# Layer-0 attention: attention-output splitting and output-weight remainder splitting moved from GpSimd to the Vector engine

A Trainium2 kernel in raw Bass, reviewed for correctness before it was run.

## The reference

~~~python
import jax, jax.numpy as jnp
from jax import lax
import numpy as np
D_MODEL = 1024
BATCH = 1
SEQ = 512
DEPTH = 2
GRID_W = 64
CTX_LEN = 256
N_EVEN = (DEPTH + 1) // 2
N_ODD = DEPTH // 2
HEAD_DIM = 64
BLK = 128
POOL_WINDOWS = (2, 4, 8, 16)
POOL_GROUPS = 4
POOL_CH = D_MODEL // 2
POOL_GC = POOL_CH // POOL_GROUPS
B_HEADS = (D_MODEL // 2) // HEAD_DIM
B_KV = B_HEADS // 4
WINDOW = 128
AB_IN = POOL_CH + (B_HEADS + 2 * B_KV) * HEAD_DIM
C_HEADS = D_MODEL // HEAD_DIM
C_KV = C_HEADS // 4
C_IN = (C_HEADS + 2 * C_KV) * HEAD_DIM
D_FF = (8 * D_MODEL // 3) // 128 * 128
ROPE_BASE = 10000.0
EPS = 1e-6
NEG = -1e30
kernel_name = "hybrid_pool_window_global_convffn_dit"
def rms_norm(x, g):
    xf = x.astype(jnp.float32)
    y = xf * lax.rsqrt(jnp.mean(xf * xf, axis=-1, keepdims=True) + EPS)
    return (y * g.astype(jnp.float32)).astype(x.dtype)
def rope_tables(T):
    rows = T // GRID_W
    row = jnp.repeat(jnp.arange(rows), GRID_W).astype(jnp.float32)
    col = jnp.tile(jnp.arange(GRID_W), rows).astype(jnp.float32)
    n_freq = HEAD_DIM // 4
    freqs = ROPE_BASE ** (-jnp.arange(n_freq, dtype=jnp.float32) / n_freq)
    ang = jnp.concatenate([row[:, None] * freqs, col[:, None] * freqs], axis=-1)
    return jnp.cos(ang), jnp.sin(ang)
def apply_rope(x, cos, sin):
    half = HEAD_DIM // 2
    T = x.shape[1]
    shp = (1, T) + (1,) * (x.ndim - 3) + (half,)
    c, s = cos.reshape(shp), sin.reshape(shp)
    xf = x.astype(jnp.float32)
    x1, x2 = xf[..., :half], xf[..., half:]
    return jnp.concatenate([x1 * c - x2 * s, x2 * c + x1 * s], axis=-1).astype(x.dtype)
def attend(q, k, v, mask=None, sink=None):
    s = jnp.einsum('bqhgd,bkhd->bhgqk', q, k).astype(jnp.float32) * (HEAD_DIM ** -0.5)
    if mask is not None:
        s = jnp.where(mask, s, NEG)
    m = jnp.max(s, axis=-1, keepdims=True)
    if sink is not None:
        sk = sink.astype(jnp.float32)[None, :, :, None, None]
        m = jnp.maximum(m, sk)
    e = jnp.exp(s - m)
    den = jnp.sum(e, axis=-1, keepdims=True)
    if sink is not None:
        den = den + jnp.exp(sk - m)
    p = (e / den).astype(v.dtype)
    return jnp.einsum('bhgqk,bkhd->bqhgd', p, v)
def windowed_latent_attention(q, k, v, kc, vc, sink):
    B, T = q.shape[:2]
    nb = T // BLK
    pad = ((0, 0), (BLK, BLK), (0, 0), (0, 0))
    kp, vp = jnp.pad(k, pad), jnp.pad(v, pad)
    qi = jnp.arange(BLK)[:, None]
    ki = jnp.arange(3 * BLK)[None, :]
    ctx_ok = jnp.ones((BLK, kc.shape[1]), dtype=bool)
    def block(n):
        start = n * BLK
        qb = lax.dynamic_slice_in_dim(q, start, BLK, axis=1)
        kb = jnp.concatenate([lax.dynamic_slice_in_dim(kp, start, 3 * BLK, axis=1), kc], axis=1)
        vb = jnp.concatenate([lax.dynamic_slice_in_dim(vp, start, 3 * BLK, axis=1), vc], axis=1)
        qpos = start + qi
        kpos = start - BLK + ki
        band = (jnp.abs(qpos - kpos) <= WINDOW) & (kpos >= 0) & (kpos < T)
        mask = jnp.concatenate([band, ctx_ok], axis=1)
        return attend(qb, kb, vb, mask, sink)
    out = lax.map(block, jnp.arange(nb))
    return jnp.moveaxis(out, 0, 1).reshape(B, T, -1)
def global_latent_attention(q, k_all, v_all):
    B, T = q.shape[:2]
    nb = T // BLK
    def block(n):
        qb = lax.dynamic_slice_in_dim(q, n * BLK, BLK, axis=1)
        return attend(qb, k_all, v_all)
    out = lax.map(block, jnp.arange(nb))
    return jnp.moveaxis(out, 0, 1).reshape(B, T, -1)
def pool_mix(u, w, scale):
    B, T = u.shape[:2]
    uf = u.astype(jnp.float32)
    cs = jnp.concatenate([jnp.zeros_like(uf[:, :1]), jnp.cumsum(uf, axis=1)], axis=1)
    t = jnp.arange(T)
    means = []
    for g, win in enumerate(POOL_WINDOWS):
        lo = jnp.clip(t - win // 2, 0, T)
        hi = jnp.clip(t + win // 2, 0, T)
        cnt = (hi - lo).astype(jnp.float32)[None, :, None]
        means.append((cs[:, hi, g] - cs[:, lo, g]) / cnt)
    pooled = jnp.stack(means, axis=2)
    d = (pooled - uf).astype(u.dtype)
    y = jnp.einsum('btgc,gce->btge', d, w).reshape(B, T, POOL_CH)
    return y * scale
def split_ab(p):
    B, T = p.shape[:2]
    o = POOL_CH
    u = p[..., :o].reshape(B, T, POOL_GROUPS, POOL_GC)
    q = p[..., o:o + B_HEADS * HEAD_DIM].reshape(B, T, B_KV, B_HEADS // B_KV, HEAD_DIM)
    o += B_HEADS * HEAD_DIM
    k = p[..., o:o + B_KV * HEAD_DIM].reshape(B, T, B_KV, HEAD_DIM)
    o += B_KV * HEAD_DIM
    v = p[..., o:o + B_KV * HEAD_DIM].reshape(B, T, B_KV, HEAD_DIM)
    return u, q, k, v
def mixer_ab(h, hc, w_in, w_out, pool_w, pool_scale, sink, cos, sin, need_ctx):
    u, q, k, v = split_ab(h @ w_in)
    uc, qc, kc, vc = split_ab(hc @ w_in)
    q, k = apply_rope(q, cos, sin), apply_rope(k, cos, sin)
    a = windowed_latent_attention(q, k, v, kc, vc, sink)
    y = jnp.concatenate([pool_mix(u, pool_w, pool_scale), a], axis=-1) @ w_out
    yc = None
    if need_ctx:
        B, L = hc.shape[:2]
        ac = attend(qc, kc, vc, None, sink).reshape(B, L, -1)
        yc = jnp.concatenate([pool_mix(uc, pool_w, pool_scale), ac], axis=-1) @ w_out
    return y, yc
def split_c(p, q_g, k_g):
    B, T = p.shape[:2]
    o = C_HEADS * HEAD_DIM
    q = p[..., :o].reshape(B, T, C_KV, C_HEADS // C_KV, HEAD_DIM)
    k = p[..., o:o + C_KV * HEAD_DIM].reshape(B, T, C_KV, HEAD_DIM)
    o += C_KV * HEAD_DIM
    v = p[..., o:o + C_KV * HEAD_DIM].reshape(B, T, C_KV, HEAD_DIM)
    return rms_norm(q, q_g), rms_norm(k, k_g), v
def mixer_c(h, hc, w_qkv, w_out, q_g, k_g, cos, sin, need_ctx):
    q, k, v = split_c(h @ w_qkv, q_g, k_g)
    qc, kc, vc = split_c(hc @ w_qkv, q_g, k_g)
    q, k = apply_rope(q, cos, sin), apply_rope(k, cos, sin)
    k_all = jnp.concatenate([k, kc], axis=1)
    v_all = jnp.concatenate([v, vc], axis=1)
    y = global_latent_attention(q, k_all, v_all) @ w_out
    yc = None
    if need_ctx:
        B, L = hc.shape[:2]
        yc = attend(qc, kc, vc).reshape(B, L, -1) @ w_out
    return y, yc
def conv_ffn(h, w_up, conv_w, conv_b, w_down):
    u = h @ w_up
    up = jnp.pad(u, ((0, 0), (1, 1), (0, 0)))
    u = up[:, :-2] * conv_w[0] + up[:, 1:-1] * conv_w[1] + up[:, 2:] * conv_w[2] + conv_b
    a, b = jnp.split(u, 2, axis=-1)
    return (jax.nn.gelu(a) * b) @ w_down
def ada_params(cvec, w, b):
    return jnp.split(jax.nn.silu(cvec) @ w + b, 6, axis=-1)
def pre_mod(x, g, shift, scale):
    return rms_norm(x, g) * (1 + scale) + shift
def post_add(x, y, g, gate):
    return x + gate * rms_norm(y, g)
def setup_inputs(seed: int = 0) -> dict:
    key = jax.random.key(seed)
    ks = jax.random.split(key, 24)
    f32 = jnp.float32
    D = D_MODEL
    def nrm(k, shape, s):
        return jax.random.normal(k, shape, f32) * s
    return {
        "x": nrm(ks[0], (BATCH, SEQ, D), 1.0),
        "c": nrm(ks[1], (BATCH, D), 1.0),
        "ctx": nrm(ks[2], (BATCH, CTX_LEN, D), 1.0),
        "c_ctx": nrm(ks[3], (D,), 1.0),
        "ada_w": nrm(ks[4], (DEPTH, D, 6 * D), 0.5 * D ** -0.5),
        "ada_b": nrm(ks[5], (DEPTH, 6 * D), 0.02),
        "mix_pre_g": 1.0 + nrm(ks[6], (DEPTH, D), 0.02),
        "mix_post_g": 1.0 + nrm(ks[7], (DEPTH, D), 0.02),
        "ffn_pre_g": 1.0 + nrm(ks[8], (DEPTH, D), 0.02),
        "ffn_post_g": 1.0 + nrm(ks[9], (DEPTH, D), 0.02),
        "ab_w_in": nrm(ks[10], (N_EVEN, D, AB_IN), D ** -0.5),
        "ab_w_out": nrm(ks[11], (N_EVEN, POOL_CH + B_HEADS * HEAD_DIM, D), D ** -0.5),
        "pool_w": nrm(ks[12], (N_EVEN, POOL_GROUPS, POOL_GC, POOL_GC), POOL_GC ** -0.5),
        "pool_scale": 1.0 + nrm(ks[13], (N_EVEN, POOL_CH), 0.1),
        "sink_logit": nrm(ks[14], (N_EVEN, B_KV, B_HEADS // B_KV), 0.5),
        "c_w_qkv": nrm(ks[15], (N_ODD, D, C_IN), D ** -0.5),
        "c_w_out": nrm(ks[16], (N_ODD, C_HEADS * HEAD_DIM, D), D ** -0.5),
        "c_q_g": 1.0 + nrm(ks[17], (N_ODD, HEAD_DIM), 0.02),
        "c_k_g": 1.0 + nrm(ks[18], (N_ODD, HEAD_DIM), 0.02),
        "ffn_w_up": nrm(ks[19], (DEPTH, D, 2 * D_FF), D ** -0.5),
        "ffn_conv_w": nrm(ks[20], (DEPTH, 3, 2 * D_FF), 3 ** -0.5),
        "ffn_conv_b": nrm(ks[21], (DEPTH, 2 * D_FF), 0.02),
        "ffn_w_down": nrm(ks[22], (DEPTH, D_FF, D), D_FF ** -0.5),
    }
def reference(x, c, ctx, c_ctx, ada_w, ada_b, mix_pre_g, mix_post_g, ffn_pre_g, ffn_post_g,
              ab_w_in, ab_w_out, pool_w, pool_scale, sink_logit,
              c_w_qkv, c_w_out, c_q_g, c_k_g,
              ffn_w_up, ffn_conv_w, ffn_conv_b, ffn_w_down):
    T = x.shape[1]
    cos, sin = rope_tables(T)
    xc = ctx
    for l in range(DEPTH):
        need_ctx = l < DEPTH - 1
        sh1, sc1, g1, sh2, sc2, g2 = [m[:, None, :] for m in ada_params(c, ada_w[l], ada_b[l])]
        csh1, csc1, cg1, csh2, csc2, cg2 = ada_params(c_ctx, ada_w[l], ada_b[l])
        h = pre_mod(x, mix_pre_g[l], sh1, sc1)
        hc = pre_mod(xc, mix_pre_g[l], csh1, csc1)
        i = l // 2
        if l % 2 == 0:
            y, yc = mixer_ab(h, hc, ab_w_in[i], ab_w_out[i], pool_w[i], pool_scale[i], sink_logit[i],
                             cos, sin, need_ctx)
        else:
            y, yc = mixer_c(h, hc, c_w_qkv[i], c_w_out[i], c_q_g[i], c_k_g[i], cos, sin, need_ctx)
        x = post_add(x, y, mix_post_g[l], g1)
        f = conv_ffn(pre_mod(x, ffn_pre_g[l], sh2, sc2), ffn_w_up[l], ffn_conv_w[l], ffn_conv_b[l], ffn_w_down[l])
        x = post_add(x, f, ffn_post_g[l], g2)
        if need_ctx:
            xc = post_add(xc, yc, mix_post_g[l], cg1)
            fc = conv_ffn(pre_mod(xc, ffn_pre_g[l], csh2, csc2), ffn_w_up[l], ffn_conv_w[l], ffn_conv_b[l], ffn_w_down[l])
            xc = post_add(xc, fc, ffn_post_g[l], cg2)
    return x
_drawn_inputs = setup_inputs
def setup_inputs(seed=0):
    import zlib
    import numpy as np
    out = dict(_drawn_inputs(seed))
    spreads = {}
    factors = {'mix_pre_g': 7.853,
     'mix_post_g': 6.608,
     'ffn_pre_g': 5.258,
     'ffn_post_g': 7.096,
     'sink_logit': 8.0,
     'c_q_g': 8.0,
     'c_k_g': 8.0,
     'ffn_conv_b': 5.403}
    for name, (base, spread) in spreads.items():
        noise = np.random.default_rng([zlib.crc32(name.encode()), seed]).standard_normal(out[name].shape)
        drawn = base * np.exp(spread * noise) if base else spread * noise
        out[name] = __import__('jax').numpy.asarray(drawn.astype(out[name].dtype))
    for name, factor in factors.items():
        out[name] = (out[name] * factor).astype(out[name].dtype)
    return out
~~~

## The kernel before

This version passed the check below.

Parts that the change does not touch are left out, as marked.

~~~python
from contextlib import ExitStack
import concourse.bass as bass
from concourse import mybir
F32 = mybir.dt.float32
F32R = mybir.dt.float32r
BF16 = mybir.dt.bfloat16
ALU = mybir.AluOpType
ACT = mybir.ActivationFunctionType
AX_X = mybir.AxisListType.X
P = 128
BANK = 512
D = 1024
KC = D // P
SEQ, CTX = 512, 256
LAT_T, CTX_T = SEQ // P, CTX // P
ALL_T = LAT_T + CTX_T
TOK = SEQ + CTX
HD = 64
GROUP = 4
POOL_CH = D // 2
POOL_WINDOWS = (2, 4, 8, 16)
PAD = max(POOL_WINDOWS) // 2
UBUF = SEQ + CTX + 4 * PAD
B_HEADS, B_KV = 8, 2
C_HEADS, C_KV = 16, 4
DFF = (8 * D // 3) // 128 * 128
FT = DFF // P
EPS = 1e-6
SCALE = HD ** -0.5
STREAMS = ((0, SEQ), (SEQ, CTX))
PADDED = ((PAD, SEQ), (SEQ + 3 * PAD, CTX))
RAW = 3
UNITS = {"proj0": 12, "out0": 8, "up0": 2 * FT, "down0": 2 * FT,
         "proj1": 12, "out1": 8, "up1": 2 * FT, "down1": FT}
RINGS = {"proj": 4, "out": 4, "up": 3, "down": 3}
FIRST_UNIT = {}
# ... lines 37 to 40 left out
VEC_ROWS = 52
ADA0_PAIRS = 2 * KC
ADA0_SLOTS = 5
C_AT = 6
CONV_ROWS = 3 * 2 * FT
BIAS_ROWS = 2 * 2 * FT
PROJ = {
# ... lines 48 to 59 left out
INTERLEAVE = ("S0 S1 F E0 D0 C S2 E1 C F D1 C E2 S3 D2 C C E3 D3 F C F".split(),
              "S0 S1 F F E0 D0 C C E1 S2 C D1 C E2 S3 D2 C C E3 D3 F".split())
OUT_DONE = (4, 3)
def fill_ada():
    at = {}
    for p in range(ADA0_PAIRS):
        at.setdefault(p + 7 if p >= 12 else 4 * (p // 3) + p % 3 + 4, []).append(("A", p, 0))
    slot = max(at) + 1
    at[slot] = [("P", 0, 0)]
    for n, (half, what) in enumerate((h, w) for w in "ZU" for h in range(2)):
        at[slot + 1 + 2 * n] = [(what, half, 0)]
        at[slot + 2 + 2 * n] = [(what.lower(), half, 0)]
    return at, slot + 9
def fill_steps(l):
    if l == 0:
        at, slot = fill_ada()
        at[0], at[1] = [("M", 2, 0), ("M", 3, 0)], [("m", 2, 0), ("m", 3, 0)]
        at.setdefault(7, []).append(("H", 0, 0))
        at.setdefault(11, []).append(("H", 1, 0))
        at[slot - 8].append(("H", 2, 0))
        at[slot - 6].append(("H", 3, 0))
        for n in range(OUT_DONE[0]):
            for u in range(4):
                at.setdefault(slot + 5 * n + u, []).append(("W", n, (2 * u, 2 * u + 1)))
            at.setdefault(slot + 5 * n + 4, []).append(("Y", n, 0))
        return at
    at = {3 * u + 2: [("H", u, 0)] for u in range(4)}
    for n in range(OUT_DONE[1]):
        first = 3 * (C_KV * n + 5) + 2
        for k in range(KC):
            at.setdefault(first + k, []).append(("W", n, (k,)))
        at.setdefault(first + KC + 1, []).append(("Y", n, 0))
    return at
BEHIND = 2
PT = BEHIND + 1
def attention_steps(groups, order, fill):
    steps, turned = [], []
    slots = order.count("C")
    filled = 0
    def product():
        g, i = turned.pop(0)
        steps.append(("V", g, i))
        if i == len(groups[g][2]) - 1:
            steps.append(("O", g, 0))
    for g in range(len(groups) + 1):
        n = len(groups[g - 1][2]) if g else 0
        at = {c * slots // n: c for c in range(n)}
        slot = 0
        for token in order:
            if token == "C":
                if slot in at:
                    steps.append(("T", g - 1, at[slot]))
                    turned.append((g - 1, at[slot]))
                    if len(turned) > BEHIND:
                        product()
                slot += 1
            elif token == "F":
                steps += fill.get(filled, [])
                filled += 1
            elif g < len(groups):
                steps.append((token[0], g, int(token[1])))
    assert filled > max(fill)
    while turned:
        product()
    return steps
SCORE_W = (5 * P, 6 * P)
def key_pieces(keys):
    out = []
    for i, t in enumerate(keys):
        if out and out[-1][1] + out[-1][2] == t * P and (i * P) % BANK:
            out[-1][2] += P
        else:
            out.append([i * P, t * P, P])
    return out
def hybrid_backbone_kernel(nc, x_in, c, ctx_in, c_ctx, ada_w, ada_b, mix_pre_g, mix_post_g, ffn_pre_g,
# ... lines 135 to 138 left out
    with es:
        cursor = [(nc.sbuf_base + 63) // 64 * 64]
        def sb(name, shape, dt=F32, at=None):
            size = 2 if dt == BF16 else 4
            for s in shape[1:]:
                size *= s
            size = (size + 63) // 64 * 64
            if at is None:
                at = cursor[0]
                cursor[0] += size
# ... lines 149 to 155 left out
        hT_lo = keep("hT_lo", [P, KC, TOK], F32R)
        raw = keep("raw", [P, RAW, 1024])
        split_at = cursor[0]
        w_hi = keep("w_hi", [P, 4, 1024], F32R)
# ... lines 160 to 245 left out
        ow_end, a = sb("ow_end", [P, 2, 1024], F32R, a)
        tops.append(a)
        ada0_at = region + 4 * (B_HEADS * TOK + 2 * B_KV * TOK + 2 * ALL_T * B_KV * HD)
        ada0_w = [sb(f"ada0_w{i}", [P, D], F32, ada0_at + i * KB4)[0] for i in range(ADA0_SLOTS)]
# ... lines 250 to 264 left out
        gelu, a = sb("gelu", [P, TOK], F32, a)
        tops.append(a)
        tail_g = [sb(f"tail_g{i}", [P, 3, TOK], F32R, region + 12 * TOK * i)[0] for i in range(2)]
        last_g = [sb(f"last_g{i}", [P, SEQ], F32R, region + 4 * TOK * i)[0] for i in range(2)]
        hT_at = split_at - RAW * 4096 - 2 * KC * TOK * 4
        y0d, b = sb("y0d", [P, ALL_T, BANK], F32, hT_at)
        sqjd, b = sb("sqjd", [P, 2, BANK], F32, b)
# ... lines 272 to 275 left out
        assert b <= hT_at + 2 * KC * TOK * 4
        assert hT_at + 2 * KC * TOK * 4 + RAW * 4096 == split_at
        assert max(tops) <= nc.sbuf_usable_end, (tops, nc.sbuf_usable_end)
        ps = es.enter_context(nc.psum_tensor("ps", [P, 8, BANK], F32))
# ... lines 280 to 282 left out
        def sem(name):
            return es.enter_context(nc.semaphore(name))
# ... lines 285 to 288 left out
        store_done = sem("store_done")
        landed = [sem(f"w_landed{i}") for i in range(RAW)]
        hi_split = sem("w_hi_split")
        lo_split = sem("w_lo_split")
        used = {k: sem(f"{k}_w_used") for k in UNITS if not k.startswith("out")}
        closed = {k: sem(f"{k}_closed") for k in ("pe", "act", "dve", "pool")}
        sems = {}
        def s(name):
            if name not in sems:
                sems[name] = sem(name)
            return sems[name]
# ... lines 300 to 321 left out
        def load_unit(sp, phase, m, src, width, turn=0, per_turn=0):
            n = FIRST_UNIT[phase] + m
            if n >= RAW:
                sp.wait_ge(lo_split, turn * per_turn + (n - RAW + 1))
            sp.dma_start(raw_view(n % RAW, src, width), src).then_inc(landed[n % RAW], 16)
        def raw_view(slot, src, width):
            v = raw[:, slot, 0:width]
            return v if len(src.shape) == 2 else v.rearrange("p (k n) -> p k n", k=src.shape[1])
        def four(ap):
            return ap.rearrange("p (a n) -> p a n", a=4)
        def out_w(l, part, u, k0=0, k1=2):
            if l == 1 and u < 2:
                gap = (hT_hi, hT_lo)[u]
                return gap[:, 4 * part + 2 * k0:4 * part + 2 * k1, SEQ:TOK]
            if l == 0:
                w = (ow_end[:, part, :], ow_gate[:, part, :], ow_ada[:, part, :], ow_ada[:, 2 + part, :])[u]
            else:
                w = (None, None, ow_x[:, part, :], ow_end[:, part, :])[u]
            return w[:, k0 * BANK:k1 * BANK].rearrange("p (a n) -> p a n", n=BANK // 2)
        def out_split_hi(act, l, u):
            n = FIRST_UNIT[f"out{l}"] + u
            act.wait_ge(landed[n % RAW], 16 * (n // RAW + 1))
            if l == 0 and u >= 2:
                act.wait_ge(s("ada0_mm"), ADA0_PAIRS)
            nc.scalar.activation(out_w(l, 0, u), four(raw[:, n % RAW, :]), ACT.Copy).then_inc(hi_split, 1)
        def out_split_lo(pool, l, u):
            n = FIRST_UNIT[f"out{l}"] + u
            pool.wait_ge(hi_split, n + 1)
            nc.gpsimd.tensor_tensor(out_w(l, 1, u), four(raw[:, n % RAW, :]), out_w(l, 0, u).bitcast(F32),
                                    ALU.subtract).then_inc(lo_split, 1)
        def out_half0(pe, l, t, k, acc):
            tt = slice(t * P, (t + 1) * P)
            u, kk = divmod(k, 2)
            outp = acc.rearrange("p (a n) -> p a n", a=2)
            return mm3(outp, hT_hi[:, k, tt], hT_lo[:, k, tt], out_w(l, 0, u, kk, kk + 1), out_w(l, 1, u, kk, kk + 1),
                       k == 0, k == KC - 1)
        def query_half(c):
            u, i = divmod(c, 2)
            return 2 * (u % 2) + i, BANK * (u < 2)
        def halves(phase, m):
            return phase == "proj0" and m >= 8
        def split_to(part, phase, m, width):
            if halves(phase, m):
                slot, c0 = query_half(2 * (m - 8))
                return part[:, slot:slot + 2, c0:c0 + BANK]
            c0 = BANK if phase == "down0" and m >= 2 * FT - 3 else 0
            return part[:, unit_slot(phase, m), c0:c0 + width]
        def split_from(phase, m, width):
            v = raw[:, (FIRST_UNIT[phase] + m) % RAW, 0:width]
            return v.rearrange("p (a n) -> p a n", a=2) if halves(phase, m) else v
        def split_hi(act, phase, m, width, turn=0, per_turn=0, free=True):
            n = FIRST_UNIT[phase] + m
            act.wait_ge(landed[n % RAW], turn * (16 * per_turn // RAW) + 16 * (n // RAW + 1))
            if halves(phase, m):
                act.wait_ge(used[phase], 2 * (m - 8) + 2)
            elif free:
                ring = RINGS[phase[:-1]]
                act.wait_ge(used[phase], turn * per_turn + (m - ring + 1))
            nc.scalar.activation(split_to(w_hi, phase, m, width), split_from(phase, m, width),
                                 ACT.Copy).then_inc(hi_split, 1)
        def split_lo(pool, phase, m, width, turn=0, per_turn=0, by=nc.gpsimd):
            n = FIRST_UNIT[phase] + m
            pool.wait_ge(hi_split, turn * per_turn + (n + 1))
            by.tensor_tensor(split_to(w_lo, phase, m, width), split_from(phase, m, width),
                             split_to(w_hi, phase, m, width).bitcast(F32), ALU.subtract).then_inc(lo_split, 1)
        def wait_split(pe, phase, m, turn=0, per_turn=0):
# ... lines 388 to 420 left out
        def setup_tensor(pe):
            pe.wait_ge(rows_landed, 16 * 6)
            for n, (t, r) in enumerate(((0, VEC_ROWS), (1, CONV_ROWS), (2, CONV_ROWS), (3, BIAS_ROWS))):
                if n == 1:
                    pe.wait_ge(s("conv_landed"), 16 * 4)
                nc.tensor.transpose(bank(n, r), vecs[0:r, t, :], ident[0:r, 0:r]).then_inc(s("rows_turned"), 1)
            close(pe, "pe")
        SETUP_DVE = 5
        SETUP_DONE = 12
        def setup_vector(dve):
# ... lines 431 to 438 left out
            dve.wait_ge(s("exp_c"), 1)
            nc.vector.tensor_scalar(silu[:, 1, :], silu[:, 0, :], 1.0, None, ALU.add).then_inc(s("setup_dve"), 1)
            dve.wait_ge(s("setup_dve"), 7)
            nc.vector.reciprocal(silu[:, 0, :], silu[:, 1, :]).then_inc(s("setup_dve"), 1)
# ... lines 443 to 457 left out
        ADA_RING = 4
        START_MACS = 8
        START_RING = 4
# ... lines 461 to 524 left out
        START_BANK, START_TURNED = 6, 7
# ... lines 526 to 607 left out
        def x_normed(dve, tag, t):
            dve.wait_ge(s("norm_rms"), norm_base(tag, "rms") + 2 * t + 2)
            nc.vector.tensor_scalar(xn[:, t, :], x[:, t, :], xrms[:, t:t + 1], None, ALU.mult).then_inc(s("norm_xn"), 1)
        NORM_RING = {"mix0": 2, "mix1": 3}
        def norm_chunk(tag, k):
# ... lines 613 to 633 left out
        def late_vector(dve):
# ... lines 635 to 639 left out
            nc.vector.tensor_copy(mask_b[:, :, :], mask_f[:, :, :]).then_inc(s("late_dve"), 1)
            nc.vector.tensor_scalar(nsink[:, :], nsink[:, :], -1.0, None, ALU.mult).then_inc(s("late_dve"), 1)
            nc.vector.tensor_copy(pw_hi[:, :, :], pw[:, :, :]).then_inc(s("late_dve"), 1)
            dve.wait_ge(s("late_dve"), 4)
# ... lines 644 to 717 left out
        U_BANK = (6, 4, 0, 2)
        U_FIRST = 2
        KV_FIRST = 2
        ACC_BANKS = ((0, 1), (6, 7, 4, 5, 0, 1))
        TURN_LAG = (2, 3)
# ... lines 723 to 941 left out
        QUERY_SPLITS = {1: 8, 2: 9, ALL_T - 1: 11}
        DIFFERENCE_AFTER = (0, 2, 6, 8)
        def window_sums(pool, windows):
            for f in windows:
                pool.wait_ge(s("u_read"), 2 * f + 2)
                src, reach = ubuf[:, f, :], 1
                for step in range(f + 1):
# ... lines 949 to 957 left out
                    elif f:
                        pool.wait_ge(s("pool_d32"), 3 * f)
                    nc.gpsimd.tensor_tensor(dst[:, lo:hi], a, b, ALU.add).then_inc(s("win_sum"), 1)
                    src = dst
                    reach += max(1, 2 ** step)
        def proj_pool(pool, l, before):
# ... lines 964 to 968 left out
            for gi, (kind, _, width, nt, _) in enumerate(PROJ[l]):
                if kind == "pool":
                    nc.gpsimd.memset(ubuf[:, :, :], 0.0).then_inc(s("u_zeroed"), 1)
                    for i in range(4):
                        split_lo(pool, phase, m, unit_width(l, m))
# ... lines 974 to 987 left out
        def proj_vector(dve, l, before):
# ... lines 989 to 993 left out
            if l:
                dve.wait_ge(s("gain_landed"), 2 * 16)
                nc.vector.tensor_scalar(qk_gain[:, 0, :], qk_gain[:, 0, :], SCALE, None, ALU.mult).then_inc(s("qk_tab"), 1)
                dve.wait_ge(s("qk_tab"), 1)
                for i in range(4):
# ... lines 999 to 1002 left out
            for n, (gi, kind, t, heads, h0) in enumerate(tiles):
                W = heads * HD
# ... lines 1005 to 1083 left out
        def pool_difference(dve, f):
            acc = sums[:, f % 2, :]
            dve.wait_ge(s("win_sum"), (f + 1) * (f + 2) // 2)
            for v, (p0, w) in enumerate(PADDED):
                e = acc[:, p0:p0 + w]
                ends = e.rearrange("p (a n) -> p a n", n=PAD)[:, 0:w // PAD:w // PAD - 1, :]
# ... lines 1090 to 1107 left out
        def attn_setup(l):
            groups = attention_groups(l)
            first = [0]
            for g in groups:
                first.append(first[-1] + len(g[2]))
            return groups, attention_steps(groups, INTERLEAVE[l], fill_steps(l)), first
        mx, negm, den, rden, esink = (small[:, i, :] for i in range(5))
        def scores(l, h, width):
# ... lines 1116 to 1118 left out
        O_BANK, FILL_BANK = 6, 7
        FIRST_HALF_BANKS = ((1, FILL_BANK), (FILL_BANK,))
# ... lines 1121 to 1172 left out
            kk = slice(4 * half, 4 * half + 4)
            for v in range(2):
                nc.vector.tensor_copy(add_col[:, 1, v, kk], turned[:, ada_row(0, 3, v), :])
                op = nc.vector.scalar_tensor_tensor(out=mul_col[:, 1, v, kk], in0=turned[:, ada_row(0, 4, v), :], scalar=1.0,
                                                    in1=cols[:, 16 + 4 * half:20 + 4 * half], op0=ALU.add, op1=ALU.mult)
            op.then_inc(s("ada0_columns"), 1)
            if half:
                rows = slice(ADA0_ROW, ADA0_ROW + ADA0_ROWS)
                nc.vector.tensor_tensor(gate_rows[rows, :], gate_rows[rows, :], ada0_post[rows, :],
                                        ALU.mult).then_inc(s("gates_made0"), 1)
        def attn_tensor(pe, l, last_turn):
            groups, steps, first = attn_setup(l)
            q_t = (q0T[:, :, :], qT[:, :].rearrange("p (h n) -> p h n", h=C_HEADS))[l]
            k_t = (k0T, kT)[l]
            v_hl = (v0, v1)[l]
            per = 2 if l == 0 else 1
            per_tile = len([g for g in groups if g[1] == 0])
            for kind, g, i in steps:
                if kind in "APZUWYHzuMm":
                    if kind == "M":
                        pool_product(pe, g)
                    elif kind == "A":
                        if g == 0:
                            pe.wait_ge(s("pool_out"), 16)
                        ada0_products(pe, g)
                    elif kind == "Z":
                        ada0_fold(pe, g)
                    elif kind == "U":
                        ada0_turn(pe, g)
                    elif kind == "W":
                        for k in i:
                            if g == 0 and k % 2 == 0:
                                wait_split(pe, f"out{l}", k // 2)
                            if k == 0 and g >= len(FIRST_HALF_BANKS[l]):
                                pe.wait_ge(s(f"mixpost{l}_ysq"), g - len(FIRST_HALF_BANKS[l]) + 1)
                            if k == 0 and g == 0 and l == 0:
                                pe.wait_ge(s("ada0_columns"), 2)
# ... lines 1210 to 1214 left out
                    continue
                j, n, keys, masks = groups[g]
                if kind == "S":
                    h = 4 * g + i
                    if h >= 2:
                        pe.wait_ge(s(f"exp_done{l}"), per * (h - 2) + 1)
                    elif h == 0:
                        pe.wait_ge(s(f"turned_read{l}"), rope_plan(l)[1][ALL_T + 1])
                    else:
# ... lines 1224 to 1228 left out
                    for part in range(2):
                        for p0, k0, w in pieces:
                            mm = nc.tensor.matmul(sc[:, p0:p0 + w], lhs, k_t[:, part, j, k0:k0 + w],
                                                  start=part == 0 and p0 % BANK == 0, stop=part == 1,
                                                  skip_group_check=True)
                    for c, t in enumerate(keys):
                        if t in masks:
                            mm = nc.tensor.matmul(sc[:, c * P:(c + 1) * P], ident_b[:, :], mask_b[:, masks[t], :],
                                                  start=False, stop=True, skip_group_check=True)
                    mm.then_inc(s(f"scores{l}"), 1)
                elif kind == "T":
                    cg = first[g] + i
                    pe.wait_ge(s(f"prob_norm{l}"), 4 * g + 4)
# ... lines 1242 to 1245 left out
                                                 probs(l)[:, g % 2, h, i * P:(i + 1) * P], ident[:, :])
                    mm.then_inc(s(f"prob_turned{l}"), 1)
                elif kind == "V":
                    cg = first[g] + i
                    pe.wait_ge(s(f"pT_lo{l}"), cg + 1)
                    if i == 0 and g:
                        pe.wait_ge(s(f"o_read{l}"), 2 * g)
                        pe.wait_ge(s(f"o_sum{l}"), 2 * g)
                    vt = v_hl[:, keys[i], j, :, :].rearrange("p a d -> p (a d)")
                    nc.tensor.matmul(bank(O_BANK), vt, pT_hi[:, cg % PT, :], start=i == 0, stop=False,
                                     skip_group_check=True)
                    mm = nc.tensor.matmul(bank(O_BANK), vt, pT_lo[:, cg % PT, :], start=False,
                                          stop=i == len(keys) - 1, skip_group_check=True)
                    mm.then_inc(s(f"pv{l}"), 1)
            close(pe, "pe")
        def attn_scalar(act, l):
            groups, steps, first = attn_setup(l)
            for kind, g, i in steps:
                if kind in "APZUWYHzuMm":
                    if kind == "m":
                        pool_hi(act, g)
                    elif kind == "H":
                        out_split_hi(act, l, g)
                    elif kind == "P":
                        act.wait_ge(s("ada0_mm"), ADA0_PAIRS)
                        nc.scalar.activation(ada0_part[:, :], bank(FILL_BANK), ACT.Copy).then_inc(s("ada0_part"), 1)
                    elif kind == "Y":
                        act.wait_ge(s(f"mixpost{l}_acc"), g + 1)
                        acc = first_half_acc(l, g)
                        first_half_scalar(act, f"mixpost{l}", four(acc), y0_tile(l, g))
                        act.wait_ge(s(f"mixpost{l}_y0"), g + 1)
                        nc.scalar.activation(acc, acc, ACT.Square,
                                             accum_out=ssum[:, 0, g:g + 1]).then_inc(s(f"mixpost{l}_ysq"), 1)
                    continue
                j, n, keys, masks = groups[g]
                h = 4 * g + i
                if kind == "E":
                    act.wait_ge(s(f"smax{l}"), h + 1)
                    W = len(keys) * P
# ... lines 1285 to 1287 left out
                    if l == 0:
                        nc.scalar.activation(esink[:, h:h + 1], nsink[:, GROUP * j + i:GROUP * j + i + 1], ACT.Exp,
                                             bias=negm[:, h:h + 1], scale=-1.0).then_inc(s(f"exp_done{l}"), 1)
                elif kind == "T":
                    cg = first[g] + i
                    act.wait_ge(s(f"prob_turned{l}"), cg + 1)
                    if cg >= PT:
                        act.wait_ge(s(f"pv{l}"), cg - PT + 1)
                    nc.scalar.activation(pT_hi[:, cg % PT, :], bank(4 + cg % 2), ACT.Copy).then_inc(s(f"pT_hi{l}"), 1)
                elif kind == "O":
                    if g == len(groups) - 1:
                        act.wait_ge(s(f"prob_turned{l}"), first[-1])
                        for m in (4, 5):
# ... lines 1301 to 1311 left out
            for n in range(len(out) - 2):
                if out[n][0] == "T" and out[n + 2][0] == "O":
                    out[n:n + 3] = [out[n + 2], out[n], out[n + 1]]
            return out
        def attn_vector(dve, l):
            groups, steps, first = attn_setup(l)
            steps = outputs_first(steps)
            dve.wait_ge(s(f"qk_steps{l}"), rope_plan(l)[0][-1])
            nden = 2 if l == 0 else 1
            def denominator(h):
                dve.wait_ge(s(f"exp_done{l}"), nden * h + nden)
                d = den
                if l == 0:
                    nc.vector.tensor_tensor(rden[:, h:h + 1], den[:, h:h + 1], esink[:, h:h + 1],
                                            ALU.add).then_inc(s(f"rden{l}"), 1)
                    dve.wait_ge(s(f"rden{l}"), 2 * h + 1)
                    d = rden
                nc.vector.reciprocal(rden[:, h:h + 1], d[:, h:h + 1]).then_inc(s(f"rden{l}"), 1)
            for kind, g, i in steps:
                if kind in "APZUWYHzuMm":
                    if kind == "m":
                        pool_lo(dve, g)
                    elif kind == "z":
                        ada0_bias_add(dve, g)
                    elif kind == "u":
                        ada0_columns(dve, g)
                    continue
                j, n, keys, masks = groups[g]
                h = 4 * g + i
                if kind == "S":
                    if l == 0 and h == 1:
                        pool_lo(dve, 1)
                    dve.wait_ge(s(f"scores{l}"), h + 1)
                    sc = scores(l, h, len(keys) * P)
                    if l == 0:
                        nc.vector.reduce_max(mx[:, h:h + 1], sc, AX_X).then_inc(s("smax_raw"), 1)
                        dve.wait_ge(s("smax_raw"), h + 1)
                        nc.vector.scalar_tensor_tensor(out=negm[:, h:h + 1], in0=mx[:, h:h + 1], scalar=-SCALE,
                                                       in1=nsink[:, GROUP * j + i:GROUP * j + i + 1],
                                                       op0=ALU.mult, op1=ALU.min).then_inc(s("smax0"), 1)
                    else:
                        nc.vector.tensor_reduce(negm[:, h:h + 1], sc, AX_X, ALU.max, negate=True).then_inc(s("smax1"), 1)
                elif kind == "D":
                    denominator(h)
                elif kind == "T":
                    cg = first[g] + i
                    dve.wait_ge(s(f"pT_hi{l}"), cg + 1)
                    nc.vector.tensor_tensor(pT_lo[:, cg % PT, :], bank(4 + cg % 2), pT_hi[:, cg % PT, :].bitcast(F32),
                                            ALU.subtract).then_inc(s(f"pT_lo{l}"), 1)
                elif kind == "O":
                    if g == len(groups) - 1:
                        split_lo(dve, f"out{l}", 4, 1024, by=nc.vector)
                    dve.wait_ge(s(f"pv{l}"), first[g + 1])
                    if g >= 2:
                        dve.wait_ge(s(f"o_split{l}"), 2 * (g - 1))
                    src = ps[0:HD, O_BANK, :].rearrange("p (a b n) -> p a b n", a=2, b=2)
                    for odd in range(2):
                        nc.vector.tensor_copy(o_tmp[64 * odd:64 * odd + 64, g % 2, :, :],
                                              src[:, :, odd, :]).then_inc(s(f"o_sum{l}"), 1)
                    if g == len(groups) - 1:
                        for m in (5, 6):
                            split_lo(dve, f"out{l}", m, 1024, by=nc.vector)
                        dve.wait_ge(s(f"o_split{l}"), 2 * g)
                        split_output(dve, l, groups, g)
            close(dve, "dve")
        def split_output(eng, l, groups, g):
            j, n = groups[g][0:2]
            c_first = 4 if l == 0 else 0
            eng.wait_ge(s(f"o_sum{l}"), 2 * g + 2)
            eng.wait_ge(s(f"o_read{l}"), 2 * g + 2)
            eng.tensor_tensor(o_tmp[:, g % 2, :, :], o_tmp[:, g % 2, :, :], o_low[:, g % 2, :, :],
                              ALU.add).then_inc(s(f"o_added{l}"), 1)
            eng.wait_ge(s(f"o_added{l}"), g + 1)
            cc = slice(c_first + 2 * j, c_first + 2 * j + 2)
            tt = slice(n * P, (n + 1) * P)
            eng.tensor_copy(hT_hi[:, cc, tt], o_tmp[:, g % 2, :, :]).then_inc(s(f"o_split{l}"), 1)
            eng.wait_ge(s(f"o_split{l}"), 2 * g + 1)
            eng.tensor_tensor(hT_lo[:, cc, tt], o_tmp[:, g % 2, :, :], hT_hi[:, cc, tt].bitcast(F32),
                              ALU.subtract).then_inc(s(f"o_split{l}"), 1)
        def attn_pool(pool, l):
            groups, steps, first = attn_setup(l)
            per = 2 if l == 0 else 1
            for kind, g, i in steps:
                if kind in "APZUWYHzuMm":
                    if kind == "H":
                        out_split_lo(pool, l, g)
                    continue
                j, n, keys, masks = groups[g]
                if kind == "D":
                    h = 4 * g + i
                    pool.wait_ge(s(f"rden{l}"), per * (h + 1))
                    pr = probs(l)[:, g % 2, i, 0:len(keys) * P]
                    nc.gpsimd.tensor_scalar(pr, pr, rden[:, h:h + 1], 1.0, ALU.mult,
                                            ALU.mult).then_inc(s(f"prob_norm{l}"), 1)
                elif kind == "O" and g < len(groups) - 1:
                    split_output(pool, l, groups, g)
            close(pool, "pool")
        gate_copy = (nc.dram_tensor("gate_copy0", (8, D), F32, kind="Internal").ap(),
                     nc.dram_tensor("gate_copy1", (2, D), F32, kind="Internal").ap())
        GATE_COPIES = (1, 3)
        def gate_out(sp, l):
            sp.wait_ge(s(f"gates_made{l}"), 1)
            if l == 0:
                sp.dma_start(gate_copy[0][:, :], gate_rows[ADA0_ROW:ADA0_ROW + 8, :]).then_inc(s("gates_out"), 16)
            else:
                for sub in range(2):
                    r = ada_row(1, (2, 5)[sub], 0)
                    sp.dma_start(gate_copy[1][sub, :].rearrange("(h n) -> h n", n=BANK), gate_rows[r:r + 33:32, 0:BANK]
                                 ).then_inc(s("gates_out"), 16)
        def gate_in(sp, l, sub):
            sp.wait_ge(s("gates_out"), 16 * GATE_COPIES[l])
            for v in range(1 if l else 2):
                row = sub if l else 6 * sub + v
# ... lines 1425 to 1436 left out
        def square_scalar(act, tag, half, t, nt, src, sqj_):
            i = square_at(tag, nt, half, t)
            if i >= 2:
                act.wait_ge(s(f"{tag}_ysq"), i - 1)
            nc.scalar.activation(four(sqj_[:, i % 2, :]), src, ACT.Square,
                                 accum_out=ssum[:, half, t:t + 1]).then_inc(s(f"{tag}_ysq"), 1)
        def post_root(pool, tag, nt, t):
            pool.wait_ge(s(f"{tag}_ysq"), square_at(tag, nt, 1, t) + 1)
            nc.gpsimd.tensor_tensor(ssum[:, 0, t:t + 1], ssum[:, 0, t:t + 1], ssum[:, 1, t:t + 1],
                                    ALU.add).then_inc(s(f"{tag}_yr"), 1)
            pool.wait_ge(s(f"{tag}_yr"), 3 * t + 1)
            nc.gpsimd.tensor_scalar(ssum[:, 0, t:t + 1], ssum[:, 0, t:t + 1], 1.0 / D, EPS, ALU.mult,
                                    ALU.add).then_inc(s(f"{tag}_yr"), 1)
            pool.wait_ge(s(f"{tag}_yr"), 3 * t + 2)
            nc.gpsimd.tensor_tensor(rms[:, t:t + 1], ssum[:, 0, t:t + 1], minus_half[:, 0:1],
                                    ALU.pow).then_inc(s(f"{tag}_yr"), 1)
        def post_pool(pool, tag, nt, then):
# ... lines 1454 to 1463 left out
        def post_count(nt, t, step, tag=""):
            if tag == "ffnpost1":
                return 4 * t + step + 1
            if tag == "mixpost1":
                place = t % 2 + 1 if step == 1 else 2 * (t % 2) + step + 1
                return first_halves(nt, t, tag) + 6 * (t // 2) + place
            return first_halves(nt, t, tag) + 3 * t + step
        def first_half_gate(dve, tag, nt, t, y0_):
            dve.wait_ge(s(f"{tag}_ysq"), square_at(tag, nt, 0, t) + 1)
            nc.vector.tensor_tensor(y0_(t), y0_(t), four(gate[:, int(t >= LAT_T), 0:BANK]),
                                    ALU.mult).then_inc(s(f"{tag}_post"), 1)
        def first_half_vector(dve, tag, nt, y0_):
# ... lines 1476 to 1483 left out
        def post_add(dve, tag, nt, t, y0, y1):
            dve.wait_ge(s(f"{tag}_yr"), 3 * t + 3)
            dve.wait_ge(s(f"{tag}_post"), post_count(nt, t, 1, tag))
            for half, y in enumerate((y0, four(y1))):
                xv = four(x[:, t, half * BANK:(half + 1) * BANK])
                nc.vector.scalar_tensor_tensor(out=xv, in0=y, scalar=rms[:, t:t + 1], in1=xv,
                                               op0=ALU.mult, op1=ALU.add).then_inc(s(f"{tag}_post"), 1)
        def post_vector(dve, tag, nt, acc_of, y0_, temps, then):
            for t in range(nt):
                y1 = temps[t % 2][:, :]
                post_gate(dve, tag, nt, t, acc_of(t), y1)
                post_add(dve, tag, nt, t, y0_(t), y1)
                if then and t and not by_scalar(then, nt, t - 1):
                    x_normed(dve, then, t - 1)
            if then:
# ... lines 1499 to 1507 left out
        OUT_BANKS = ((1, 3, 0, 2, 4, 5, 1, 3), (0, 2, 4, 1, 3))
        TURN_BANKS = (6, 7, 5)
        TURN_BEHIND = ({6: (0,), 7: (1, 2)}, {3: (0,), 4: (1,), 5: (2,)})
        MID_TILES = (((0, 1, 2, 3), (4, 5)), ((0, 1), (2, 3)))
# ... lines 1512 to 1548 left out
        def out_tensor(pe, l, nt):
# ... lines 1550 to 1556 left out
            for n, batch in enumerate(batches):
# ... lines 1558 to 1561 left out
                for k in range(KC):
# ... lines 1563 to 1580 left out
                    for j in TURN_BEHIND[l].get(k, ()) if last else ():
                        if j == 0:
                            pe.wait_ge(s(f"o_read{l}"), 2 * len(groups))
                            pe.wait_ge(s(f"o_sum{l}"), 2 * len(groups))
                            pe.wait_ge(s(f"{tag}_ysq"), OUT_DONE[l])
                        mid_turn(pe, l, j)
# ... lines 1587 to 1772 left out
        DOWN_WIDTH = (BANK, D)
        TURN = 6
        TURNS = 2 * FT // TURN
        MAC_AT = 2
# ... lines 1777 to 1840 left out
        def up_scalar(act, l, nt):
            phase = f"up{l}"
            T = nt * P
# ... lines 1844 to 1879 left out
        def up_vector(dve, l, nt):
            streams = STREAMS[:1 if nt == LAT_T else 2]
            T = nt * P
# ... lines 1883 to 1922 left out
        DTURNS = FT // 3
        DOWN_TAIL = 6
# ... lines 1925 to 1989 left out
        def down_activation(act, l, nt, m, i, first=False):
            T = nt * P
# ... lines 1992 to 2031 left out
        def down_remainder(dve, l, nt, half, m, i, first=False):
            T = nt * P
# ... lines 2034 to 2144 left out
        NT = {0: ALL_T, 1: LAT_T}
# ... lines 2146 to 2200 left out
        def _(pool):
            nc.gpsimd.memset(start_bias[:, :], 0.0).then_inc(s("bias_cleared"), 1)
            close(pool, "pool")
            start_pool(pool)
# ... lines 2205 to 2229 left out
def shape_constants():
# ... lines 2231 to 2239 left out
    rope[0, :SEQ] = np.tile(np.cos(ang), 2)
    rope[1, :SEQ] = np.tile(np.sin(ang), 2)
# ... lines 2242 to 2251 left out
_INS = ["x", "c", "ctx", "c_ctx", "ada_w", "ada_b", "mix_pre_g", "mix_post_g", "ffn_pre_g", "ffn_post_g",
        "ab_w_in", "ab_w_out", "pool_w", "pool_scale", "sink_logit", "c_w_qkv", "c_w_out", "c_q_g", "c_k_g",
        "ffn_w_up", "ffn_conv_w", "ffn_conv_b", "ffn_w_down"]
def kernel(**inputs):
# ... lines 2256 to 2261 left out
    args = [nc.dram_tensor(n, a.shape, mybir.dt.from_np(a.dtype), kind="ExternalInput").ap()
            for n, a in arrays.items()]
    args.append(nc.dram_tensor("out_dram", (1, SEQ, D), F32, kind="ExternalOutput").ap())
# ... lines 2265 to 2268 left out
~~~

## The change

In layer 0 the change takes two kinds of elementwise work off GpSimd, so that it is left with normalising the probabilities. The low parts of the first four output-weight units are now made by the Vector engine at new "h" fill steps, each placed shortly after the ScalarE "H" step that makes the high part. The add-and-split of each group's attention output is also moved to the Vector engine. It is held in `owed` and issued after the next denominator, so that the Vector engine does not stall on ScalarE's half of the output. Layer 1 keeps its GpSimd path.

~~~diff
--- before.py
+++ after.py
@@ -77,8 +77,10 @@
         at.setdefault(7, []).append(("H", 0, 0))
         at.setdefault(11, []).append(("H", 1, 0))
         at[slot - 8].append(("H", 2, 0))
         at[slot - 6].append(("H", 3, 0))
+        for u, place in enumerate((8, 12, slot - 7, slot - 4)):
+            at.setdefault(place, []).append(("h", u, 0))
         for n in range(OUT_DONE[0]):
             for u in range(4):
                 at.setdefault(slot + 5 * n + u, []).append(("W", n, (2 * u, 2 * u + 1)))
             at.setdefault(slot + 5 * n + 4, []).append(("Y", n, 0))
@@ -343,12 +345,12 @@
             act.wait_ge(landed[n % RAW], 16 * (n // RAW + 1))
             if l == 0 and u >= 2:
                 act.wait_ge(s("ada0_mm"), ADA0_PAIRS)
             nc.scalar.activation(out_w(l, 0, u), four(raw[:, n % RAW, :]), ACT.Copy).then_inc(hi_split, 1)
-        def out_split_lo(pool, l, u):
+        def out_split_lo(pool, l, u, by=nc.gpsimd):
             n = FIRST_UNIT[f"out{l}"] + u
             pool.wait_ge(hi_split, n + 1)
-            nc.gpsimd.tensor_tensor(out_w(l, 1, u), four(raw[:, n % RAW, :]), out_w(l, 0, u).bitcast(F32),
+            by.tensor_tensor(out_w(l, 1, u), four(raw[:, n % RAW, :]), out_w(l, 0, u).bitcast(F32),
                                     ALU.subtract).then_inc(lo_split, 1)
         def out_half0(pe, l, t, k, acc):
             tt = slice(t * P, (t + 1) * P)
             u, kk = divmod(k, 2)
@@ -1187,9 +1189,9 @@
             v_hl = (v0, v1)[l]
             per = 2 if l == 0 else 1
             per_tile = len([g for g in groups if g[1] == 0])
             for kind, g, i in steps:
-                if kind in "APZUWYHzuMm":
+                if kind in "APZUWYHhzuMm":
                     if kind == "M":
                         pool_product(pe, g)
                     elif kind == "A":
                         if g == 0:
@@ -1260,9 +1262,9 @@
             close(pe, "pe")
         def attn_scalar(act, l):
             groups, steps, first = attn_setup(l)
             for kind, g, i in steps:
-                if kind in "APZUWYHzuMm":
+                if kind in "APZUWYHhzuMm":
                     if kind == "m":
                         pool_hi(act, g)
                     elif kind == "H":
                         out_split_hi(act, l, g)
@@ -1326,12 +1328,15 @@
                                             ALU.add).then_inc(s(f"rden{l}"), 1)
                     dve.wait_ge(s(f"rden{l}"), 2 * h + 1)
                     d = rden
                 nc.vector.reciprocal(rden[:, h:h + 1], d[:, h:h + 1]).then_inc(s(f"rden{l}"), 1)
+            owed = None
             for kind, g, i in steps:
-                if kind in "APZUWYHzuMm":
+                if kind in "APZUWYHhzuMm":
                     if kind == "m":
                         pool_lo(dve, g)
+                    elif kind == "h":
+                        out_split_lo(dve, l, g, by=nc.vector)
                     elif kind == "z":
                         ada0_bias_add(dve, g)
                     elif kind == "u":
                         ada0_columns(dve, g)
@@ -1352,8 +1357,11 @@
                     else:
                         nc.vector.tensor_reduce(negm[:, h:h + 1], sc, AX_X, ALU.max, negate=True).then_inc(s("smax1"), 1)
                 elif kind == "D":
                     denominator(h)
+                    if owed is not None:
+                        split_output(nc.vector, l, groups, owed)
+                        owed = None
                 elif kind == "T":
                     cg = first[g] + i
                     dve.wait_ge(s(f"pT_hi{l}"), cg + 1)
                     nc.vector.tensor_tensor(pT_lo[:, cg % PT, :], bank(4 + cg % 2), pT_hi[:, cg % PT, :].bitcast(F32),
@@ -1367,8 +1375,10 @@
                     src = ps[0:HD, O_BANK, :].rearrange("p (a b n) -> p a b n", a=2, b=2)
                     for odd in range(2):
                         nc.vector.tensor_copy(o_tmp[64 * odd:64 * odd + 64, g % 2, :, :],
                                               src[:, :, odd, :]).then_inc(s(f"o_sum{l}"), 1)
+                    if l == 0 and g < len(groups) - 1:
+                        owed = g
                     if g == len(groups) - 1:
                         for m in (5, 6):
                             split_lo(dve, f"out{l}", m, 1024, by=nc.vector)
                         dve.wait_ge(s(f"o_split{l}"), 2 * g)
@@ -1391,10 +1401,10 @@
         def attn_pool(pool, l):
             groups, steps, first = attn_setup(l)
             per = 2 if l == 0 else 1
             for kind, g, i in steps:
-                if kind in "APZUWYHzuMm":
-                    if kind == "H":
+                if kind in "APZUWYHhzuMm":
+                    if kind == "H" and l:
                         out_split_lo(pool, l, g)
                     continue
                 j, n, keys, masks = groups[g]
                 if kind == "D":
@@ -1402,9 +1412,9 @@
                     pool.wait_ge(s(f"rden{l}"), per * (h + 1))
                     pr = probs(l)[:, g % 2, i, 0:len(keys) * P]
                     nc.gpsimd.tensor_scalar(pr, pr, rden[:, h:h + 1], 1.0, ALU.mult,
                                             ALU.mult).then_inc(s(f"prob_norm{l}"), 1)
-                elif kind == "O" and g < len(groups) - 1:
+                elif kind == "O" and l and g < len(groups) - 1:
                     split_output(pool, l, groups, g)
             close(pool, "pool")
         gate_copy = (nc.dram_tensor("gate_copy0", (8, D), F32, kind="Internal").ap(),
                      nc.dram_tensor("gate_copy1", (2, D), F32, kind="Internal").ap())
~~~

## The check

The check is the build for the chip, then a run in the instruction-level simulator with its race detector on. The run must end, and the outputs must be finite and agree with the reference within bounds. The ways it can end:

A. it passes
B. a data race: two accesses to the same memory (SBUF, PSUM or DRAM) that nothing orders, a PSUM bank conflict among them
C. a semaphore race: a wait that different increments can meet, or an increment or clear that is not ordered with a wait and can change what the wait sees
D. deadlock or hang: instructions wait on each other for ever, whether the build finds the cycle, the simulator stops, or the run times out
E. NaN or inf turns up in an output or on the way
F. wrong values: finite, but they differ from the reference by more than the check allows
G. a read of memory that was never written or still holds another tile's data, or an access out of bounds
H. the build refuses the kernel: no space, an operand or instruction that the hardware rules do not allow, or a check of the builder such as low-precision accumulation
I. the chip stops the program with an error

## The review, before the run

**Deferred output split (least trusted place).** For layer 0 the pool branch is now `elif kind == "O" and l and g < len(groups) - 1`, so GpSimd never splits there. The Vector engine sets `owed = g` at O, and the only place that clears it is inside `elif kind == "D"`. Every O(g) except the last therefore needs a later D step.

Trace `attention_steps` with `BEHIND = 2`. T steps of group g-1 are emitted in trip g. Two products stay in `turned`, so O(g) comes at the second T of trip g+2. The layer-0 order has six C slots.
- With 4 or 5 keys, the second T is at slot 1, and D1 follows.
- With 2 keys (context), the T steps are at slots 0 and 3, and D3 follows.

For trips below `len(groups)` each debt is paid in its own trip, and no debt is overwritten.

Layer 0 should have `B_KV` × `ALL_T` = 12 groups. O(10) is emitted in trip 12. There `elif g < len(groups)` is false, so trip 12 has no S, E or D at all. `owed = 10` is set and nothing reads it again. `while turned: product()` then emits only V steps and O(11). Fill steps carry no D either, and `outputs_first` only reorders. The result does not depend on the exact group count, because O(len-2) always falls in the trip without D.

At O(11) the Vector engine meets these waits:
- `wait_ge(o_split, 2 * (g - 1))` needs 20. Groups 0 to 9 give exactly 20, so it passes.
- After `split_lo` of units 5 and 6, `dve.wait_ge(s(f"o_split{l}"), 2 * g)` needs 22.

The missing two increments belong to `split_output` of group 10, which no engine issues. The Vector engine stops there. Group 11 is never split, `close(dve, "dve")` is never reached, and the output projection cannot complete. Before the change GpSimd supplied this split, since 10 < 11.

**o_tmp and o_low reuse in earlier trips.** O(g) overwrites slot g%2 two trips after split(g-2) was issued on the same engine, and the `o_split` wait guards it. Inside `split_output` the waits on `o_sum`, `o_read`, `o_added` and `o_split` order each read after its write. Safe.

**Mid-loop cycle.** The flush waits `o_read >= 2g+2` from ScalarE's O(g). That needs `pv`, whose last V needs only `pT_lo` values the Vector engine made earlier. No cycle.

**Output-weight low halves.** H is at fill indices 7, 11, 24, 26 and h at 8, 12, 25, 28. Each h follows its H and waits `hi_split >= n + 1`. Units 2 and 3 inherit the `ada0_mm` wait through ScalarE. Every index is below 51, the last Y, and 13 trips give 52 F slots, so the assert holds.

**lo_split with two incrementing engines.** The projection increments come from GpSimd for units 0 to 7 and from the Vector engine for units 8 to 11, and the out0 ones now from the Vector engine. By trip 2 the Vector engine has consumed scores that depend on the whole projection, so the increments should be ordered. Overlays beneath `ow_end` and `ow_gate` are partly hidden and carry a small race risk.

**W steps.** If groups run tile by tile, as `per_tile` suggests, tile 3 uses groups 6 and 7. They are split by trip 9 and its W starts at index 47, in trip 11. Fine.

**Dispatch, shapes, numerics.** "h" is added to all four dispatch strings. The operations and dtypes are the same on another engine, and no PSUM operand reaches GpSimd. No numeric change.

Chances: A 4%, B 3%, C 2%, D 88%, E 0.5%, F 1%, G 0.5%, H 1%, I 0%.
Forecast: D

## The result

The version deadlocked.

~~~text
DeadlockException: Deadlock detected!
simulate(): machine quiescent with 53 timeline(s) still parked — deadlock:
  core 0 I-11423: parked on SemWait { wait: SyncWait { sync_type: semaphore, id: 181, ant_name: Some("o_split0"), wait_mode: sem_ge_imm, wait_value: Some(22), wait_reg: None }, receive_overhead_ns: 11 }
  core 0 I-2492: parked on DeviceAcquire { device: Engine { engine: PE, component: WAIT_STAGE }, role: OTHER, parts: DeviceParts { mask: 65535, mode: 0 } }
  core 0 I-2492: parked on SemWait { wait: SyncWait { sync_type: semaphore, id: 181, ant_name: Some("o_split0"), wait_mode: sem_ge_imm, wait_value: Some(24), wait_reg: None }, receive_overhead_ns: 29 }
  core 0 I-2493: parked on DeviceAcquire { device: Engine { engine: PE, component: WAIT_STAGE }, role: OTHER, parts: DeviceParts { mask: 65535, mode: 0 } }
  core 0 I-2494: parked on DeviceAcquire { device: Engine { engine: PE, component: WAIT_STAGE }, role: OTHER, parts: DeviceParts { mask: 65535, mode: 0 } }
  core 0 I-2495: parked on DeviceAcquire { device: Engine { engine: PE, component: WAIT_STAGE }, role: OTHER, parts: DeviceParts { mask: 65535, mode: 0 } }
  core 0 I-2496: parked on DeviceAcquire { device: Engine { engine: PE, component: WAIT_STAGE }, role: OTHER, parts: DeviceParts { mask: 65535, mode: 0 } }
  core 0 I-2497: parked on DeviceAcquire { device: Engine { engine: PE, component: WAIT_STAGE }, role: OTHER, parts: DeviceParts { mask: 65535, mode: 0 } }
  core 0 I-2498: parked on DeviceAcquire { device: Engine { engine: PE, component: WAIT_STAGE }, role: OTHER, parts: DeviceParts { mask: 65535, mode: 0 } }
  core 0 I-2499: parked on DeviceAcquire { device: Engine { engine: PE, component: WAIT_STAGE }, role: OTHER, parts: DeviceParts { mask: 65535, mode: 0 } }
  core 0 I-2508: parked on DeviceAcquire { device: Engine { engine: PE, component: WAIT_STAGE }, role: OTHER, parts: DeviceParts { mask: 65535
~~~

## The repair

A later version passed the same check. Against the failing version:

~~~diff
--- before.py
+++ after.py
@@ -1375,18 +1375,20 @@
                     src = ps[0:HD, O_BANK, :].rearrange("p (a b n) -> p a b n", a=2, b=2)
                     for odd in range(2):
                         nc.vector.tensor_copy(o_tmp[64 * odd:64 * odd + 64, g % 2, :, :],
                                               src[:, :, odd, :]).then_inc(s(f"o_sum{l}"), 1)
                     if l == 0 and g < len(groups) - 1:
                         owed = g
                     if g == len(groups) - 1:
                         for m in (5, 6):
                             split_lo(dve, f"out{l}", m, 1024, by=nc.vector)
+                        if owed is not None:
+                            split_output(nc.vector, l, groups, owed)
                         dve.wait_ge(s(f"o_split{l}"), 2 * g)
                         split_output(dve, l, groups, g)
             close(dve, "dve")
         def split_output(eng, l, groups, g):
             j, n = groups[g][0:2]
             c_first = 4 if l == 0 else 0
             eng.wait_ge(s(f"o_sum{l}"), 2 * g + 2)
             eng.wait_ge(s(f"o_read{l}"), 2 * g + 2)
             eng.tensor_tensor(o_tmp[:, g % 2, :, :], o_tmp[:, g % 2, :, :], o_low[:, g % 2, :, :],
~~~

## Why

**The lines.** In layer 0 GpSimd no longer splits any attention output, because its branch became `elif kind == "O" and l and g < len(groups) - 1:`. For every group but the last, the Vector engine only notes the debt at an O step, with `owed = g`. It pays the debt in one place, under `elif kind == "D"`. A group before the last whose O step has no later D step is never split; the last group is split at its own O step.

**Which group that is.** The tool's two wait values, 22 and 24, fit 12 groups: 2 × 11 and 2 × 12. `attention_steps` runs `for g in range(len(groups) + 1)`, so trips 0 to 12. The T steps of group g-1 come in trip g. With `BEHIND = 2`, the newest two products are held back until the loop ends, so for every group but the last O(g) comes at the second T step of trip g+2.

In trips up to 11 a D token follows that place: D1 when the second T is at slot 1, D3 when it is at slot 3. The debts of groups 0 to 9 are therefore paid in trips 2 to 11.

O(10) falls in trip 12. There `elif g < len(groups)` is false, so S, E and D tokens produce nothing. `while turned: product()` adds only V steps and O(11). So `owed` stays 10 and nothing reads it.

**The stop.** Each `split_output` raises `o_split0` by 2, so groups 0 to 9 bring it to 20. At O(11) the Vector engine runs these lines in code order:
- It passes `dve.wait_ge(s(f"o_split{l}"), 2 * (g - 1))`, which asks for 20.
- It copies the output and splits units 5 and 6.
- It reaches `dve.wait_ge(s(f"o_split{l}"), 2 * g)`, which asks for 22. This matches the first parked entry.
- Behind that wait, in the same stream, stands `split_output(dve, l, groups, g)`, the source of increments 23 and 24.

The increments 21 and 22 belong to group 10, and no engine has them in its program. This is a missing producer, not a ring of engines holding one another. The PE wait for 24 (I-2492) is downstream: it needs group 11's split, which stands behind the Vector engine's wait. The other instructions parked on the PE `WAIT_STAGE` queue behind that.

**The repair.** It adds `if owed is not None:` and `split_output(nc.vector, l, groups, owed)` before the wait for 22. At O(11) `owed` is 10, so the call issues the missing split and brings the count to 22. The wait then passes and group 11's split brings the count to 24.

Group 10 uses slot 0 of `o_tmp` and group 11 slot 1, so the late split still finds its data there. In layer 1 `owed` is never set, so the new lines do nothing. This is a cure: the missing work is done and no wait was loosened. The whole repair is these two lines. The "h" steps and the moved weight remainders are unchanged and did not cause the stop.

**Not settled.** The message does not name the engine of I-11423 and does not print the semaphore's current value. Among the printed lines only `2 * g` at g = 11 gives 22. The line of the PE wait for 24 is left out, and the list of 53 parked timelines is cut off.

## On a chip

The chip would hang as well, because after 20 the only increments of the semaphore left are those of group 11's split, and they stand behind the wait for 22 in the same program, whatever the timing. This rests on the code; the Trainium skill, "Debugging Trainium Hangs", lists an unsatisfiable set of semaphore waits among the causes of kernel hangs. No chip run is shown.

## The review in hindsight

The forecast was right in both letter and cause. The deciding step was to demand that every "O(g) except the last therefore needs a later D step" and then to follow the schedule into its extra trip: "O(10) is emitted in trip 12. There `elif g < len(groups)` is false". Counting 20 increments against the wait for 22 turned that into a certain stop, and the tool printed the same 22.

The review also predicted that group 11 would never be split and the output projection could not complete, which agrees with the PE wait for 24. Its leftover worry, a small race under the output-weight overlays, did not come true in the repaired version, which keeps those lines and passed with the race detector on. No real flaw shows.

## What to carry to other kernels

When work is deferred to a later step of another kind, check that such a step follows every producer, above all in the trips that only drain a software pipeline. A pending variable needs a flush after its last producer and before the first wait that counts its increments. When work moves between engines, recount each semaphore: the increments left in all programs must reach the largest wait value.
